# A change to a kernel

A Trainium2 kernel in raw Bass. Each change is traced through the code before it is run; then its result is given, and at the end why.

## The inputs

From the reference program:

~~~python
D_MODEL = 1024
BATCH = 1
SEQ = 512
DEPTH = 1
MEM_LEN = 256
A_HEADS = 8
A_HEAD_DIM = 64
A_WIDTH = A_HEADS * A_HEAD_DIM
MOBA_BLOCK = 256
MOBA_TOPK = 3
Q_BLOCK = 128
G_HEADS = 4
G_WIDTH = D_MODEL - A_WIDTH
G_HEAD_V = G_WIDTH // G_HEADS
G_KEY_WIDTH = G_WIDTH // 2
G_HEAD_K = G_KEY_WIDTH // G_HEADS
G_GATE_RANK = 16
G_GATE_NORM = 16.0
G_CHUNK = 64
MIX_WIDTH = A_WIDTH + G_WIDTH
IN_SPLITS = (A_WIDTH, A_WIDTH, A_WIDTH, G_KEY_WIDTH, G_KEY_WIDTH, G_WIDTH, G_GATE_RANK, G_WIDTH)
IN_COLS = 3 * A_WIDTH + 2 * G_KEY_WIDTH + G_WIDTH + G_GATE_RANK + G_WIDTH
X_HEADS = 4
X_HEAD_DIM = D_MODEL // X_HEADS
D_FF = 4 * D_MODEL
RP_BUCKETS = 32
RP_MAX_DIST = 128
EPS = 1e-6
GMLP_WIDTH = 512
GMLP_GROUPS = 4
GMLP_GROUP_DIM = GMLP_WIDTH // GMLP_GROUPS
CHUNK = 128
ATTN_PATTERNS = ((128, 1), (512, 4), (2048, 16))
N_ATTN_GROUPS = len(ATTN_PATTERNS)
HEADS_PER_GROUP = 4
HEAD_DIM = 128
ATTN_GROUP_WIDTH = HEADS_PER_GROUP * HEAD_DIM
ROPE_DIM = HEAD_DIM // 4
def setup_inputs(seed=0):
    out = dict(first_inputs(seed))
    for name, value in second_inputs(seed + 1).items():
        if name != "x":
            out[name + "_2"] = value
    return out
def setup_inputs(seed=0):
    import zlib
    import numpy as np
    out = dict(_drawn_inputs(seed))
    spreads = {}
    factors = {'norm_xattn': 8.0,
     'norm_mem': 6.001,
     'b_gate_2': 8.0,
     'ln_v_bias_2': 5.854,
     'norm_mlp': 3.855}
    for name, (base, spread) in spreads.items():
        noise = np.random.default_rng([zlib.crc32(name.encode()), seed]).standard_normal(out[name].shape)
        drawn = base * np.exp(spread * noise) if base else spread * noise
        out[name] = __import__('jax').numpy.asarray(drawn.astype(out[name].dtype))
    for name, factor in factors.items():
        out[name] = (out[name] * factor).astype(out[name].dtype)
    return out
~~~

## The kernel

This version passes the check below. Parts that the changes do not touch are left out, as marked.

~~~python
import math
from contextlib import ExitStack
from itertools import chain
import numpy as np
import concourse.bass as bass
from concourse import mybir
F32 = mybir.dt.float32
F32R = mybir.dt.float32r
I32 = mybir.dt.int32
ACT = mybir.ActivationFunctionType
ALU = mybir.AluOpType
AX = mybir.AxisListType
P = 128
T = 512
TT = T // P
D = 1024
KC = D // P
M = 256
MT = M // P
A_HEADS, A_DIM = 8, 64
G_HEADS, G_DK, G_DV, G_RANK = 4, 64, 128, 16
# ... lines 22 to 25 left out
B_HEADS, B_DIM = 4, 128
# ... lines 27 to 30 left out
EPS = 1e-6
# ... lines 32 to 34 left out
WORDS = 1024
# ... lines 36 to 75 left out
class Unit:
    def __init__(self, n, slot, source, load):
        self.n, self.slot, self.source, self.load = n, slot, source, load
class Step:
# ... lines 80 to 86 stand in the diff
        self.rows, self.half, self.bank, self.blk, self.mid = rows, half, bank, blk, mid
        self.first, self.splits = first, splits
        self.ready, self.qk_ready, self.after = ready, qk_ready, after
        self.tiles, self.gains, self.chunks, self.row, self.row_n = tiles, gains, chunks, row, row_n
        self.of = of
        self.fused = fused
        self.units, self.tiles_free, self.held = units, tiles_free, held
        self.roped, self.packed, self.rstd, self.xn, self.hi, self.xrows, self.smax, self.merged = (
            roped, packed, rstd, xn, hi, xrows, smax, merged)
# ... lines 96 to 101 stand in the diff
class Schedule:
    def __init__(self):
        self.items, self.body, self.open = [], None, []
        self.fills, self.counts = [0] * 8, {}
        self.group, self.loaded = 0, []
        self.last_bank = None
        self.n_units, self.slot, self.n_raw, self.n_down = 0, 0, 0, 0
        self.loads, self.raw_units = [], []
        self.mine, self.coming = [], [self.unit(("first", t)) for t in range(4)]
    def fill(self, bank):
        c = [self.fills[bank], 0]
        self.fills[bank] += 1
        if self.body is not None:
            self.open.append((c, ("bank", bank)))
        return c
# ... lines 117 to 121 left out
    def count(self, name, n):
        c = [self.counts.get(name, 0), 0]
        self.counts[name] = c[0] + n
        if self.body is not None:
            self.open.append((c, ("count", name)))
        return c
    def add(self, kind, banks=(), counts=(), **more):
        fields = dict(more)
        for name, n in dict(counts).items():
            fields[name] = self.count(name, n)
        st = Step(kind, list(banks), [self.fill(b) for b in banks], **fields)
        (self.items if self.body is None else self.body).append(st)
        return st
# ... lines 135 to 142 left out
        self.slot = (self.slot + 1) % 8
# ... lines 144 to 177 left out
        elif kind in UNITS:
# ... lines 179 to 182 left out
        self.before = (list(self.fills), dict(self.counts), self.group, self.n_units, self.n_raw, self.n_down)
        self.again = [u.slot for u in self.coming]
    def end_loop(self):
        fills, counts, group, n_units, n_raw, n_down = self.before
# ... lines 187 to 204 left out
        for u, slot in zip(self.coming, self.again):
# ... lines 206 to 208 left out
        self.slot = (self.again[-1] + 1) % 8
# ... lines 210 to 213 left out
        for _ in self.bank_steps(*args, **more):
            pass
    def bank_steps(self, out, major, src, rows=KC, banks=4, halves=1, ready=None, blk=0, mid=None, dst=None, p=None,
# ... lines 217 to 226 left out
        for i in range(steps):
# ... lines 228 to 231 left out
            splits_lo = None
            if by_tile:
                self.early_free = free
                splits = [self.split_of(u, free) for u in (self.coming[0:2] if i == 0 else [])]
                splits_lo = splits[0:1]
# ... lines 237 to 255 left out
            counts = {"up": {"sq": 1}, "mix": {"yg": 1}, "merge": {"hi": 1, "merged": 1}, "rope": {"packed": 1}, "vx": {"hi": 1}}.get(out, {})
# ... lines 257 to 269 left out
            elif fused or pairs:
                together.append(st)
                st.fused = together if together_at else None
                st.first = i < 2
                if together_at:
                    together = []
                if pairs and i == 3:
                    st.tiles_free = (0, 1, 2)
# ... lines 278 to 283 stand in the diff
        for _ in steps:
            pass
        out, self.items = self.items, out
        return out
    def products(self, dst, first=False):
# ... lines 289 to 299 left out
        held = self.count("lo_a", 7)
        for j in range(7):
# ... lines 302 to 309 left out
            yield self.add("product", banks, n=j, dst=dst, first=first, splits=splits,
                           units=[self.placed(self.mine[j])], held=held, of=ends, sum_a=sums, sq=squared)
        self.last_bank = 5
def at(count, turn, plus=0):
    value, growth = count
    if turn is None or growth == 0:
        return value + plus
# ... lines 317 to 322 stand in the diff
SCORES = (3, 4, 5, 6, 7)
SCORE_PLACES = [(0, 3, 0, 0), (1, 3, 2, 0), (0, 2, 1, 0), (1, 2, 3, 0), (0, 1, 4, 0), (1, 0, 3, 3 * P), (0, 0, 1, 3 * P), (1, 1, 4, 2 * P)]
WINDOW = 2 * P
BAND_PLACES = [(0, RADIUS, WINDOW - RADIUS), (1, 0, WINDOW), (2, 0, WINDOW), (3, 0, WINDOW - RADIUS)]
PAIRS = [(j, i) for i in range(TT) for j in range(i)]
def make_schedule():
    s = Schedule()
    s.applied, s.scaled_at, s.rstd_at, s.gained = [None] * TT, [None] * TT, {}, {}
    s.turned, s.added = {}, {}
    def go(steps, n):
        for _ in range(n):
            next(steps, None)
    def scale_rms(src, tt, at_):
        if at_ == "evac":
            at_ = ready()
        return s.add("scale_rms", src=src, n=tt, ready=at_)
    def scale_by(src, tt):
        st = s.add("scale", counts={"rstd": 1, "xn": 1}, src=src, n=tt)
        if tt == 0:
            s.scaled = st.xn
    def scale(src, tt, at_):
        scale_rms(src, tt, at_)
        scale_by(src, tt)
# ... lines 346 to 358 stand in the diff
        s.first_half = sq.sq_sum
    def guard(what, of, cols_of, plus):
        s.added[what] = s.add("guard", counts={"mean": 1}, made=of, chunks=cols_of, half=plus).mean
    def moments(mode, tt, yg=None):
        st = s.add("moments", (), {"rstd": 1}, mode=mode, n=tt, yg=yg, mean=s.added["mix" if mode == "mix" else (mode, tt)])
        s.rstd_at[mode, tt] = st.rstd[0]
    def apply(mode, tt):
        counts = {"final": {"xn": 1}, "mix": {"xrows": 2}, "last": {}}[mode]
        from_psum = mode == "mix"
        st = s.add("apply", (), counts, mode=mode, n=tt, rstd=[s.rstd_at[mode, tt], 0],
                   made=None if from_psum else [s.gained[mode, tt], 0], ready=s.gained[mode, tt] if from_psum else None)
        s.applied[tt] = st.xrows
        s.scaled_at[tt] = st.xn
    def again(tt):
        made = [s.counts.get("sq_sum", 0), 0]
        guard(("again", tt), ("sq_sum", made), (tt, tt + 1), EPS)
        st = s.add("again", (), {"rstd": 1, "sq_sum": 2}, n=tt, xrows=s.applied[tt], mean=s.added["again", tt])
        s.rstd_at["again", tt] = st.rstd[0]
    def gain(tt):
        st = s.add("gain", (), {"xn": 2}, n=tt, rstd=[s.rstd_at["again", tt], 0])
# ... lines 379 to 381 left out
        st = s.add("turn2", (b, b + 1), mode=mode, n=tt, xn=s.scaled_at[tt])
        s.turned[tt] = st
        return filled_by(st)
    def turned(tt, sides=(0, 1), lowered_too=True):
# ... lines 386 to 389 left out
    def lowered(tt, sides=(0, 1)):
# ... lines 391 to 393 left out
        for tt in range(TT):
# ... lines 395 to 398 left out
    def all_out():
        return [(b, s.fills_of(b), 0) for b in range(8)]
# ... lines 401 to 403 left out
        def up(after=None):
# ... lines 405 to 415 left out
        for _ in range(2):
# ... lines 417 to 420 left out
        up(after="fold")
        after_last()
        steps = s.bank_steps("add", "tok", "parts", rows=4, halves=2, dst=dst)
# ... lines 424 to 427 left out
        last(s.bank_steps("add", "tok", "act", rows=4, halves=2, dst=dst, by_tile=True))
    for tt in range(TT):
# ... lines 430 to 458 left out
    for tt in range(MT):
# ... lines 460 to 473 left out
        st = s.add("mem_turn", banks, {"hi": len(chunks)}, chunks=chunks, xn=s.scaled)
# ... lines 475 to 517 left out
    st = s.add("og_turn", (4, 5, 6, 7), {"hi": 4})
# ... lines 519 to 541 left out
    xo = s.ahead(s.bank_steps("add", "tok", "mid", dst="x", blk=0, in_parts=True))
# ... lines 543 to 557 left out
    tile_by_tile(s.bank_steps("add", "tok", "mid", dst="x", blk=1), lambda tt: scale("x", tt, "evac"))
# ... lines 559 to 561 left out
    roped = [None]
    def project(p, halved=None, of=None):
        for dst in ("q", "k"):
# ... lines 565 to 568 left out
        for tt in range(TT):
# ... lines 570 to 585 left out
        of = []
# ... lines 587 to 598 left out
    for p in range(PATTERNS):
# ... lines 600 to 605 left out
        for h in range(B_HEADS):
            go(steps, 1)
            t = s.add("bt_t", t_banks, h=h, p=p, ready=filled_by(qk))
            early = p > 0 and h + 1 < B_HEADS
# ... lines 610 to 645 left out
    first = list(s.bank_steps("mix", "tok", "act", ready=merged_ready, blk=0))
    guard("mix", ("sq_mix", first[-1].yg), (4, 8), EPS)
    steps, turned_at = s.bank_steps("mix", "tok", "act", blk=1), []
    for tt in range(TT):
        st = next(steps)
# ... lines 651 to 666 left out
    of = []
# ... lines 668 to 674 left out
        for tt in range(TT):
# ... lines 676 to 684 left out
def two_blocks(nc, a, out):
    s = make_schedule()
    with ExitStack() as ctx:
        def sem(name):
            return ctx.enter_context(nc.semaphore(name))
# ... lines 690 to 693 left out
        KB = 1024
# ... lines 695 to 705 left out
        w_hi = place("w_hi", "whi", [8, WORDS], F32R)
        w_lo = place("w_lo", "wlo", [8, WORDS], F32R)
        act_hi = place("act_hi", "act", [KC, T], F32R)
        act_lo = place("act_lo", "act", [KC, T], F32R, 16 * KB)
# ... lines 710 to 721 left out
        row = const("row", [D])
        eps = const("eps", [1])
        sumsq = const("sumsq", [16])
        lnv = const("lnv", [16])
        rstd = const("rstd", [16])
# ... lines 727 to 734 left out
        nmax = const("nmax", [A_HEADS, TT])
# ... lines 736 to 791 left out
        sq = place("sq", "v", [4, T])
# ... lines 793 to 804 left out
        slot = lambda name, n, shape, skip=0: place(name, *(("y", shape, F32, 8 * KB * n + skip) if n < 2 else
                                                           ("uv"[n - 2], shape, F32, skip) if n < 4 else
                                                           ("mid", shape, F32, 8 * KB * (n - 4) + skip)))
# ... lines 808 to 824 left out
        waste = place("waste", "mid", [2, D], skip=16 * KB)
        gained = {"final": y, "mix": h_tok, "last": h_tok}
        psum = ctx.enter_context(nc.psum_tensor("banks", [P, 8, 512], F32))
        bias_dram = nc.dram_tensor("bias_dram", [A_HEADS, REL], F32).ap()
        skew_dram = nc.dram_tensor("skew_dram", [A_HEADS, P, REL], F32).ap()
        stat_dram = nc.dram_tensor("stat_dram", [PATTERNS, T, B_HEADS * 2], F32).ap()
        x_dram = nc.dram_tensor("x_dram", [P, TT * D], F32).ap()
        share_dram = nc.dram_tensor("share_dram", [PATTERNS, T * B_HEADS], F32).ap()
        bank_done = [sem(f"bank_done{b}") for b in range(8)]
        bank_free = [sem(f"bank_free{b}") for b in range(8)]
        raw_in = [sem(f"raw_in{n}") for n in range(RAW)]
        first_in = [sem(f"first_in{n}") for n in range(4)]
# ... lines 837 to 842 stand in the diff
        fold_made, parked, x_again = sem("fold_made"), sem("parked"), sem("x_again")
        sq_made = sem("sq_made")
        hi_a, lo_a, sum_a = sem("hi_a"), sem("lo_a"), sem("sum_a")
        rstd_made = sem("rstd_made")
# ... lines 847 to 858 left out
        smax, shares_made, row_scored = sem("smax"), sem("shares_made"), sem("row_scored")
# ... lines 860 to 863 left out
        packed, roped = sem("packed"), sem("roped")
        row_in = sem("row_in")
# ... lines 866 to 871 left out
        merged = sem("merged")
        stored = sem("stored")
        yb_first = sem("yb_first")
        xg_first, xg_last = sem("xg_first"), sem("xg_last")
        row2_in, row3_in = sem("row2_in"), sem("row3_in")
        out_made = sem("out_made")
        sq_mix, sq_sum, mean_made = sem("sq_mix"), sem("sq_sum"), sem("mean_made")
# ... lines 879 to 908 left out
        def col(name, n=0, rows=P):
            return cols[0:rows, COLS[name] + n:COLS[name] + n + 1]
# ... lines 911 to 954 left out
        def _(sp):
# ... lines 956 to 962 left out
            def load(kind, slot, tile, free, turn):
                wait(sp, lo_w, at(free, turn))
                t = at(tile, turn)
                src = a["weights"][t] if isinstance(t, int) else a["weights"][bass.ds(t, 1)].rearrange("o p w -> p (o w)")
                if kind == "raw":
                    sp.dma_start(w_raw[:, slot, :], src).then_inc(raw_in[slot], 16)
                else:
                    sp.dma_start(w_down[:, slot, :], src).then_inc(down_in[slot], 16)
# ... lines 971 to 992 left out
            for tt in range(TT):
                for half in range(2):
                    cols_of = slice(512 * half, 512 * half + 512)
                    sp.wait_ge(out_made, 2 * tt + half + 1)
                    sp.dma_start(out[P * tt:P * tt + P, cols_of], x[:, tt, cols_of]).then_inc(stored, 16)
            sp.wait_ge(stored, 16 * 2 * TT)
        @block.tensor
        def _(pe):
            def product(out_ap, lhs, rhs, start, stop):
                pe.matmul(out_ap, lhs[0], rhs[0], start=start, stop=False)
                pe.matmul(out_ap, lhs[0], rhs[1], start=False, stop=False)
                return pe.matmul(out_ap, lhs[1], rhs[0], start=False, stop=stop)
            def warm(n):
                pe.wait_ge(pad_made, 2)
                for _ in range(n):
                    pe.matmul(psum[:, 7, :], g_both[:, 0, :], g_both[:, 4:8, :].rearrange("q c r -> q (c r)"), start=True, stop=True)
            def begin(bank, count, turn):
                wait(pe, bank_free[bank], at(count, turn))
# ... lines 1011 to 1016 stand in the diff
                if not st.fused:
                    begin(st.bank, st.fill[0], turn)
                if st.after == "yb" and st.half == 0 and st.bank == 0:
                    pe.wait_ge(yb_split, 1)
                for k in range(st.rows):
                    tile = k // 2 + st.half * (st.rows // 2)
                    if (st.first or st.fused) and k % 2 == 0:
                        pe.wait_ge(lo_w, at(st.units[tile][0], turn, 1))
                    if st.rows == 4 and st.out == "add" and st.first and st.half == 0 and k == 0:
                        pe.wait_ge(lo_a, at(st.part, turn))
                    if st.ready is not None:
                        wait_ready(pe, st.ready[k:k + 1], turn)
                    for one in st.fused or (st,):
                        if st.fused and k == 0:
                            begin(one.bank, one.fill[0], turn)
                        mm = contract(one, k, tile)
                        if k == st.rows - 1:
# ... lines 1034 to 1039 stand in the diff
                if st.src == "mid":
                    m = k // 4 if st.mid is None else st.mid
                    act = (mid_hi[m][:, k % 4, :], mid_lo[m][:, k % 4, :])
                elif st.src == "parts":
                    m = ((0, 1), (2, 6))[n // 2][k // 2]
                    act = [x_[:, m, k % 2, n % 2 * P:n % 2 * P + P] for x_ in (a_hi, a_lo)]
                elif st.src == "memT":
# ... lines 1047 to 1063 left out
            def part_of(steps, h, ready, turn):
                pe.wait_ge(lo_w, at(steps[0].units[h][0], turn, 1))
# ... lines 1066 to 1073 left out
            def half_of(steps, side, ready, turn):
                tokens = slice(2 * P * side, 2 * P * side + 2 * P)
                wait_ready(pe, ready, turn)
                for st in steps:
                    if side == 0:
                        begin(st.bank, st.fill[0], turn)
                    for k in range(st.rows):
                        if side == 0 and st.nth == 0 and k % 2 == 0:
                            pe.wait_ge(lo_w, at(st.units[k // 2][0], turn, 1))
# ... lines 1083 to 1087 left out
            def handle(st, turn):
# ... lines 1089 to 1096 left out
                elif k == "turn2":
                    src = h_tok if st.mode == "final" else y
                    for g, b in enumerate(st.banks):
                        if g == 0 or st.mode == "mix":
                            pe.wait_ge(xn_made, at(st.xn, turn, g + 1))
# ... lines 1102 to 1105 left out
                elif k == "product":
                    unit, slot = st.units[0]
                    pe.wait_ge(lo_w, at(unit, turn, 1))
                    pe.wait_ge(lo_a, at(st.held, turn, st.n - 6))
                    for t, b in enumerate(st.banks):
                        begin(b, st.fill[t], turn)
                        for c in range(2):
                            mm = product(psum[:, b, :], [x_[:, st.n, c, t * P:t * P + P] for x_ in (a_hi, a_lo)],
# ... lines 1114 to 1121 stand in the diff
                                pe.wait_ge(ident_in, 16)
# ... lines 1123 to 1136 stand in the diff
                    for c in range(KC):
                        pe.matmul(psum[:, 4, :], g_both[:, c, :], act_hi[:, c, :], start=(c == 0), stop=False)
                        mm = pe.matmul(psum[:, 4, :], g_both[:, c, :], act_lo[:, c, :], start=False, stop=(c == KC - 1))
                    mm.then_inc(bank_done[4], 1)
# ... lines 1141 to 1265 left out
                elif k == "bt_t":
                    blocks, src = blocks_of(st.p), p_b(st)
# ... lines 1268 to 1359 left out
        def _(act):
# ... lines 1361 to 1386 left out
            def gemm(st, turn):
# ... lines 1388 to 1403 left out
                elif st.out == "mix":
# ... lines 1405 to 1407 left out
                    act.activation(waste[:, st.nth // 2, st.nth % 2 * 512:st.nth % 2 * 512 + 512], psum[:, b, :], ACT.Square, scale=D ** -0.5,
                                   accum_out=sumsq[:, 4 + 4 * st.blk + st.nth:5 + 4 * st.blk + st.nth]).then_inc(sq_mix, 1)
# ... lines 1410 to 1437 left out
                elif st.out == "merge":
                    act.wait_ge(merged, at(st.merged, turn, 1))
                    act.activation(act_hi[:, 4 * st.half + b, :], gate[st.half][:, b, :], ACT.Copy).then_inc(hi_made, 1)
            def handle(st, turn):
                k = st.kind
                if k == "start":
                    split(st, turn)
                    if st.n == 1:
                        act.wait_ge(glr_in, 16)
                        act.wait_ge(pad_made, 2)
                        act.activation(g_both[:, :, 0:G_RANK], g_raw[:], ACT.Copy).then_inc(glr_hi, 1)
                        act.activation(g_both[:, :, 2 * G_RANK:3 * G_RANK], g_raw[:], ACT.Copy).then_inc(glr_hi, 1)
                elif k == "gemm":
                    gemm(st, turn)
                elif k == "product":
                    split(st, turn)
                    act.wait_ge(sq_made, at(st.sq, turn))
                    for j in (st.n - 1, st.n) if st.n == 6 else (st.n - 1,):
                        if j >= 0:
                            b, count = st.of[j]
                            act.wait_ge(bank_done[b], at(count, turn))
                            part_hi(st, j, turn)
                elif k == "whole":
                    act.wait_ge(sq_made, at(st.sq, turn))
                    act.wait_ge(lo_a, at(st.held, turn))
                    if st.dst == "parts":
                        act.activation(a_hi[:, 2], sq[:, 0:2, low_], ACT.Copy).then_inc(hi_a, 1)
                    else:
                        for c in range(4):
                            act.activation(act_hi[:, c, :], sq[:, c, :], ACT.Copy).then_inc(hi_a, 1)
                elif k == "split":
                    split(st, turn)
                elif k == "parts":
                    act.wait_ge(sq_made, at(st.sq, turn))
                    for j in range(7):
                        part_hi(st, j, turn)
                elif k == "scale_rms":
                    src, junk = (mem, memn) if st.src == "mem" else (x, y)
# ... lines 1476 to 1481 left out
                        wait_ready(act, st.ready[tt:tt + 1], turn)
                    then(act.activation(junk[:, tt, :], src[:, tt, :], ACT.Square, accum_out=sumsq[:, tt:tt + 1]))
                    rms(slice(tt, tt + 1), D, rstd_made)
                elif k == "rms_x":
# ... lines 1486 to 1491 stand in the diff
                    if st.mode != "final":
                        wait_ready(act, st.ready, turn)
                    else:
                        if st.half == 1:
                            wait_ready(act, st.ready, turn)
                            act.activation(waste[:, 1, :], x[:, tt, :], ACT.Square, scale=D ** -0.5, accum_out=sumsq[:, tt:tt + 1])
                        act.wait_ge((xg_first, xg_last)[st.half], at(st.made, turn, 1))
                    act.activation(waste[:, 0, part], y[:, tt, part], ACT.Square, scale=D ** -0.5, accum_out=halves[st.half]
                                   ).then_inc(sq_sum, 1)
                    act.wait_ge(sq_sum, at(st.sq_sum, turn, 1))
                elif k == "moments":
                    tt = st.n
                    one = lambda t_, n: t_[:, n + tt:n + tt + 1]
                    if st.mode == "mix":
                        act.wait_ge(sq_mix, at(st.yg, turn, 1))
                    act.wait_ge(mean_made, at(st.mean, turn, 1))
# ... lines 1508 to 1512 left out
                    act.activation(one(rstd, 0), one(lnv, 0), ACT.Exp, scale=-0.5).then_inc(rstd_made, 1)
                elif k == "row2":
                    then(act.activation(lnv[:, 4:8], sumsq[:, 0:4], ACT.Ln, bias=eps[:, 0:1]))
                    act.activation(rstd[:, 4:8], lnv[:, 4:8], ACT.Exp, scale=-0.5).then_inc(rstd_made, 1)
                elif k == "again":
                    tt = st.n
                    halves = [sumsq[:, tt:tt + 1], sumsq[:, 12 + tt:13 + tt]]
                    for half in range(2):
                        act.wait_ge(x_rows, at(st.xrows, turn, half + 1))
                        part = slice(512 * half, 512 * half + 512)
                        act.activation(waste[:, 1, part], x[:, tt, part], ACT.Square, scale=D ** -0.5, accum_out=halves[half]
                                       ).then_inc(sq_sum, 1)
                    act.wait_ge(sq_sum, at(st.sq_sum, turn, 2))
                    act.wait_ge(mean_made, at(st.mean, turn, 1))
                    then(act.activation(lnv[:, 4 + tt:5 + tt], halves[1], ACT.Ln, bias=halves[0]))
                    act.activation(rstd[:, 4 + tt:5 + tt], lnv[:, 4 + tt:5 + tt], ACT.Exp, scale=-0.5).then_inc(rstd_made, 1)
                elif k == "turned":
                    g = st.half
                    b = st.of.banks[g]
                    act.wait_ge(bank_done[b], at(st.of.fill[g], turn, 1))
                    act.activation(act_hi[:, 4 * g:4 * g + 4, st.n * P:st.n * P + P], psum[:, b, :].rearrange("q (c t) -> q c t", c=4),
# ... lines 1534 to 1543 stand in the diff
                        act.activation(ex_g[:, pair, :], psum[:, 5 + pair, :], ACT.Abs, bias=col("b_gate", pair)
                                       ).then_inc(gate_abs, 1)
                    act.wait_ge(gate_abs, 2)
                    then(act.activation(ex_g[:], ex_g[:], ACT.Exp, scale=-1.0))
                    act.activation(ex_g[:], ex_g[:], ACT.Ln, bias=1.0).then_inc(gate_log, 1)
                    act.wait_ge(lev_diff, 2)
                    act.activation(ex_g[:], ex_g[:], ACT.Exp, scale=1.0 / G_NORM).then_inc(lev_exp, 1)
                elif k == "level":
                    n = st.n + 2 if st.n < len(LEVELS) else 1
                    if n < len(LEVELS):
                        act.wait_ge(lev_diff, 2 * n + 2)
                        act.activation(ex_g[:], ex_g[:], ACT.Exp, scale=1.0 / G_NORM).then_inc(lev_exp, 1)
                elif k == "farprep":
# ... lines 1557 to 1561 left out
                    act.activation(k_far[:], k_far[:], ACT.Exp, scale=1.0 / G_NORM).then_inc(far_exp, 1)
                elif k == "k_turn":
                    b = st.banks[0]
                    act.wait_ge(bank_done[b], at(st.fill[0], turn, 1))
                    act.activation(k_tok[:, 0:2].rearrange("q j p d -> q (j p d)"), psum[:, b, :], ACT.Copy).then_inc(bank_free[b], 1)
                elif k == "glaout":
                    for i in range(TT):
# ... lines 1569 to 1571 left out
                        act.activation(square_g[:, i % 2, :], psum[:, SIDE[i], :], ACT.Square).then_inc(sq_g, 1)
                        act.wait_ge(ss_g, i + 1)
                        rms(slice(4 * i, 4 * i + 4), G_DV, rstd_g)
                elif k == "mem_turn":
                    act.wait_ge(cols_in, 16)
                    for n, c in enumerate(st.chunks):
                        b = st.banks[n // 2]
                        act.wait_ge(bank_done[b], at(st.fill[n // 2], turn, 1))
                        act.activation(mem_hi[:, c, :], psum[:, b, n % 2 * M:n % 2 * M + M], ACT.Copy, scale=col("norm_mem", c)).then_inc(hi_made, 1)
                elif k == "og_turn":
                    for c, b in enumerate(st.banks):
                        act.wait_ge(bank_done[b], at(st.fill[c], turn, 1))
                    for c, b in enumerate(st.banks):
                        act.activation(mid_hi[1][:, c, :], psum[:, b, :], ACT.Copy, scale=col("g_norm")).then_inc(hi_made, 1)
# ... lines 1586 to 1625 left out
                elif k == "bt_qk":
                    act.wait_ge(smax, at(st.smax, turn, 1))
                    for i in range(TT):
                        if st.p == 0:
                            _, lo, w = BAND_PLACES[i]
# ... lines 1631 to 1633 left out
                        ins = act.activation(p_b(st)[:, p0:p0 + w], psum[:, b, c0:c0 + w], ACT.Exp,
                                             bias=nbias[:, st.h, i:i + 1], scale=B_DIM ** -0.5,
                                             accum_out=mden[:, st.p, i, st.h, 1:2])
# ... lines 1637 to 1661 left out
        def _(dve):
# ... lines 1663 to 1667 left out
            def split(st, turn):
                for n, slot, kind, raw, load, free in st.splits_lo:
                    split_waits(dve, free, turn)
                    dve.wait_ge(hi_w, at(n, turn, 1))
                    dve.tensor_tensor(w_lo[:, slot, :], landed(kind, raw), w_hi[:, slot, :], ALU.subtract).then_inc(lo_w, 1)
# ... lines 1673 to 1689 left out
            def gemm(st, turn):
# ... lines 1691 to 1698 left out
                if plain is not None and not plain[3]:
                    filled()
                    dve.tensor_scalar(plain[0], plain[1], plain[2], None, ALU.mult).then_inc(bank_free[b], 1)
                elif st.out == "vx":
                    part = slice(512 * st.blk, 512 * st.blk + 512)
                    dve.wait_ge(hi_made, at(st.hi, turn, 1))
                    dve.tensor_tensor(vx_lo[:, b, part], psum[:, b, :], vx_hi[:, b, part], ALU.subtract).then_inc(bank_free[b], 1)
# ... lines 1706 to 1712 stand in the diff
                    if st.after == "x_back":
                        dve.wait_ge(x_back[st.nth], 16)
                    part = dst[:, st.nth, col0:col0 + 512]
                    dve.tensor_tensor(part, psum[:, b, :], part, ALU.add).then_inc(bank_free[b], 1)
                elif st.out == "up":
                    dve.wait_ge(bank_free[b], at(st.fill[0], turn, 1))
                    dve.tensor_tensor(sq[:, b, :], sq[:, b, :], sq[:, b, :], ALU.mult).then_inc(sq_made, 1)
                    if st.nth == TT - 1:
                        split(st, turn)
                elif st.out == "rope":
                    dve.wait_ge(packed, at(st.packed, turn, 1))
                    dve.tensor_copy(per_pattern(qk_b[st.dst][st.p][:, b, :], st.p), natural(psum[:, b, :], st.p)).then_inc(bank_free[b], 1)
                elif st.out == "mix":
                    dve.wait_ge(row_in, 16 * 4)
                    dve.wait_ge(sq_mix, at(st.yg, turn, 1))
                    cols_of = slice(512 * st.blk, 512 * st.blk + 512)
                    dve.tensor_tensor(h_tok[:, st.nth, cols_of], psum[:, b, :], row[:, cols_of], ALU.mult).then_inc(bank_free[b], 1)
                elif st.out == "bra":
                    filled()
                    g = gate[st.half][:, b, :]
                    dve.tensor_tensor(g, psum[:, b, :], g, ALU.mult).then_inc(bank_free[b], 1)
                elif st.out == "merge":
# ... lines 1735 to 1737 left out
                    dve.tensor_tensor(ga, ga, gb, ALU.add).then_inc(merged, 1)
                    split(st, turn)
                    if (st.half, b) == (1, TT - 1):
                        dve.wait_ge(hi_made, at(st.hi, turn, 1))
                        dve.tensor_tensor(act_lo[:, 4 + b, :], ga, act_hi[:, 4 + b, :], ALU.subtract).then_inc(bank_free[b], 1)
            def handle(st, turn):
                k = st.kind
                if k == "start":
                    split(st, turn)
                    if st.n == 1:
                        dve.wait_ge(glr_hi, 2)
                        for n in range(2):
                            hi, lo = (slice(k * G_RANK, k * G_RANK + G_RANK) for k in (2 * n, 2 * n + 1))
                            dve.tensor_tensor(g_both[:, :, lo], g_raw[:], g_both[:, :, hi], ALU.subtract).then_inc(glr_lo, 1)
# ... lines 1752 to 1774 left out
                    if st.dst == "y":
                        dve.wait_ge(parked, 16)
                elif k == "scale":
                    src, dst = (mem, memn) if st.src == "mem" else (x, y)
# ... lines 1779 to 1784 stand in the diff
                    src = x if st.mode == "final" else y
                    dve.tensor_tensor(gained[st.mode][:, st.n, 512:D], src[:, st.n, 512:D], row[:, 512:D], ALU.mult).then_inc(xg_last, 1)
                    dve.wait_ge(xg_last, at(st.made, turn, 1))
                elif k == "apply":
                    tt, xg = st.n, gained[st.mode]
                    r = rstd[:, tt:tt + 1]
                    dve.wait_ge(rstd_made, at(st.rstd, turn, 1))
                    if st.mode == "mix":
                        wait_ready(dve, st.ready, turn)
                    else:
                        dve.wait_ge(xg_first, at(st.made, turn, 1))
                    if st.mode == "final":
                        dve.wait_ge(row2_in, 16)
                        dve.scalar_tensor_tensor(h_tok[:, tt, :], xg[:, tt, :], r, row2[:], ALU.mult, ALU.mult).then_inc(xn_made, 1)
                    elif st.mode == "mix":
# ... lines 1800 to 1804 left out
                        dve.wait_ge(x_rows, at(st.xrows, turn, 2))
# ... lines 1806 to 1811 left out
                elif k == "guard":
                    signal, count = st.made
                    dve.wait_ge({"sq_sum": sq_sum, "sq_mix": sq_mix}[signal], at(count, turn, 1))
                    mean = sumsq[:, st.chunks[0]:st.chunks[1]]
                    dve.tensor_scalar(mean, mean, st.half, None, ALU.add).then_inc(mean_made, 1)
                elif k == "gain":
                    tt = st.n
                    dve.wait_ge(rstd_made, at(st.rstd, turn, 1))
                    dve.wait_ge(row3_in, 16)
                    for half in range(2):
                        part = slice(512 * half, 512 * half + 512)
                        dve.scalar_tensor_tensor(y[:, tt, part], x[:, tt, part], rstd[:, 4 + tt:5 + tt], row3[:, part], ALU.mult, ALU.mult
                                                 ).then_inc(xn_made, 1)
                elif k == "lowered":
                    g = st.half
                    b = st.of.banks[g]
                    dve.wait_ge(hi_made, at(st.made, turn, 1))
                    part = (slice(None), slice(4 * g, 4 * g + 4), slice(st.n * P, st.n * P + P))
                    dve.tensor_tensor(act_lo[part], psum[:, b, :].rearrange("q (c t) -> q c t", c=4), act_hi[part], ALU.subtract
# ... lines 1831 to 1840 stand in the diff
                    dve.wait_ge(bias_out, 16)
                    dve.tensor_copy(glr_t[:], psum[0:4 * G_RANK, 4, :]).then_inc(bank_free[4], 1)
                elif k == "gate":
                    for pair in range(2):
                        dve.wait_ge(gate_abs, pair + 1)
                        ins = dve.tensor_scalar(lev[0][:, pair, :], psum[:, 5 + pair, :], col("b_gate", pair), 0.0, ALU.add, ALU.min)
# ... lines 1847 to 2085 left out
        def _(pool):
# ... lines 2087 to 2097 left out
            def handle(st, turn):
# ... lines 2099 to 2178 left out
                elif k == "square" and st.half == 0:
# ... lines 2180 to 2183 left out
                    src = x if st.mode == "final" else y
# ... lines 2185 to 2212 left out
                elif k == "stats":
                    wait_ready(pool, st.ready, turn)
                    src, dst = mden[:, st.p].rearrange("q t h s -> q t (h s)"), stat_dram[st.p]
# ... lines 2216 to 2259 left out
    half = ROPE_DIM // 2
# ... lines 2261 to 2273 left out
def lay_out(inputs):
# ... lines 2275 to 2277 left out
    tiles = []
    for name, r0, rows, c0, n in GROUPS:
# ... lines 2280 to 2307 left out
~~~

## The check

Each version is built for the chip and then run in the instruction-level simulator with its race detector on. The run must end, and the outputs must be finite and agree with the reference within bounds. A version can fail by a data race, a semaphore race, a deadlock, NaN or inf, wrong values, a read of memory that it has not written, or a refusal by the build. The simulator fills memory that was never written with NaN and refuses most reads of bytes that still belong to an earlier tile.

## Change 1, to the kernel above

~~~diff
--- before.py
+++ after.py
@@ -80,7 +80,7 @@
     def __init__(self, kind, banks, fill, *, n=0, h=0, p=None, out=None, major=None, src=None, dst=None, rows=KC,
                  half=0, first=False, splits=(), ready=None, bank=0, blk=0, mid=None,
                  after=None, tiles=TT, gains=(), chunks=(), row=None, row_n=0, qk_ready=None,
-                 of=None, fused=(), units=(), tiles_free=(), held=None, roped=None, packed=None, rstd=None, xn=None, hi=None, xrows=None, smax=None, merged=None, nmax=None, part=None, sum_a=None, sq=None, nth=0, halved=False, mode=None, made=None, splits_lo=None, yg=None, banks_of=(0, TT), mean=None, sq_sum=None):
+                 of=None, fused=(), units=(), tiles_free=(), held=None, roped=None, packed=None, rstd=None, xn=None, hi=None, xrows=None, smax=None, merged=None, nmax=None, part=None, sum_a=None, sq=None, nth=0, halved=False, mode=None, made=None, splits_lo=None, yg=None, banks_of=(0, TT), mean=None, sq_sum=None, early=None, pieces=None):
         self.kind, self.banks, self.fill = kind, banks, fill
         self.n, self.h, self.p = n, h, p
         self.out, self.major, self.src, self.dst = out, major, src, dst
@@ -96,6 +96,7 @@
         self.part, self.sum_a, self.sq = part, sum_a, sq
         self.nth, self.halved, self.mode, self.made = nth, halved, mode, made
         self.yg, self.banks_of = yg, banks_of
+        self.early, self.pieces = early, pieces
         self.mean, self.sq_sum = mean, sq_sum
         self.nmax = nmax
         self.splits_lo = splits if splits_lo is None else splits_lo
@@ -278,6 +279,7 @@
                     self.count("tile_done", 3)
             if i == steps - 1:
                 self.last_bank = bank
+                st.pieces = [(bank, st.fill[0]), (5, self.fill(5))] if by_tile and dst == "y" else None
             yield st
     def ahead(self, steps):
         out, self.items = self.items, []
@@ -317,6 +319,7 @@
     assert value + plus > 0
     return turn * growth + (value + plus)
 SIDE = (4, 5, 6, 7)
+LATE = T - P
 CAUSAL = [(i, k) for i in range(TT) for k in range(i + 1)]
 BAND = [(n // 2, (n + 1) // 2) for n in range(2 * TT - 1)]
 OWN = [(i, i) for i in range(TT)]
@@ -346,13 +349,19 @@
     def transposed(tiles, gains, dst, src, of=None):
         chunks = [4, 5, 6, 7, 0, 1, 2, 3] if src == "mix" else list(range(KC))
         st = s.add("turn", range(KC), {"hi": KC}, tiles=tiles, gains=gains, dst=dst, src=src, chunks=chunks,
-                   ready=all_out() if src == "mix" else None, of=of)
+                   ready=all_out() if src == "mix" else None, of=of,
+                   early=s.count("early", 1) if tiles == TT and of != "opening" else None)
         return [(chunks.index(c), st.fill[chunks.index(c)], 1) for c in range(KC)]
     def norm(gain, dst, tiles=TT, of=None):
         return transposed(tiles, [gain] * KC, dst, s.scaled, of)
     def square(mode, tt, half, st, row_n):
         made = s.count(("xg_first", "xg_last")[half], 1)
         s.gained[mode, tt] = made[0]
+        if st.pieces:
+            guard((mode, tt), ("sq_sum", s.first_half), (4 + tt, 5 + tt), EPS)
+            s.added[mode, tt] = s.add("square", counts={"sq_sum": 2, "mean": 1}, mode=mode, n=tt, half=half, row_n=row_n, made=made,
+                                      pieces=st.pieces).mean
+            return
         sq = s.add("square", counts={"sq_sum": 1}, mode=mode, n=tt, half=half, row_n=row_n, made=made, ready=[(st.bank, st.fill[0], 1)])
         if half == 1:
             guard((mode, tt), ("sq_sum", s.first_half), (4 + tt, 5 + tt), EPS * EPS if mode == "final" else EPS)
@@ -837,6 +846,7 @@
         hi_w = sem("hi_w")
         lo_w = sem("lo_w")
         hi_made = sem("hi_made")
+        tiles_turned, hi_early, lo_early = sem("tiles_turned"), sem("hi_early"), sem("lo_early")
         down_in = [sem(f"down_in{n}") for n in range(4)]
         sum_w = sem("sum_w")
         tile_done = sem("tile_done")
@@ -1011,6 +1021,9 @@
             def gemm(st, turn):
                 if st.fused is None:
                     return
+                if st.pieces:
+                    in_pieces(st, turn)
+                    return
                 if st.halved is not None:
                     half_of(st.fused, 1, st.halved, turn)
                     return
@@ -1034,6 +1047,16 @@
                             mm.then_inc(bank_done[one.bank], 1)
                     if k % 2 == 1 and tile in st.tiles_free:
                         mm.then_inc(tile_done, 1)
+            def in_pieces(st, turn):
+                for piece, (bank, count) in enumerate(st.pieces):
+                    begin(bank, count, turn)
+                    cols_of = slice(2 * P * piece, 2 * P * piece + 2 * P)
+                    for k in range(st.rows):
+                        slot = st.units[k // 2 + st.half * 2][1]
+                        act = [x_[:, k, st.nth * P:st.nth * P + P] for x_ in (act_hi, act_lo)]
+                        w = [x_[:, slot, (k % 2) * 512:(k % 2) * 512 + 512][:, cols_of] for x_ in (w_hi, w_lo)]
+                        mm = product(psum[:, bank, cols_of], act, w, k == 0, k == st.rows - 1)
+                    mm.then_inc(bank_done[bank], 1)
             def contract(st, k, tile, tokens=None):
                 slot = st.units[tile][1]
                 b, n = st.bank, st.nth
@@ -1114,8 +1137,9 @@
                                          [x_[:, slot, c * 512:c * 512 + 512] for x_ in (w_hi, w_lo)], c == 0, c == 1)
                         mm.then_inc(bank_done[b], 1)
                 elif k == "turn":
-                    in_turn = lambda tt: (0, 1, 2, 4, 5, 6, 7, 3) if tt == 0 else range(KC)
-                    for n, tt in [(n, tt) for tt in range(st.tiles) for n in in_turn(tt)]:
+                    last_order = range(KC) if st.early is None else (1, 2, 3, 4, 0, 5, 6, 7) if st.of is None else (1, 2, 3, 4, 5, 6, 0, 7)
+                    in_turn = lambda tt: (0, 1, 2, 4, 5, 6, 7, 3) if tt == 0 else last_order if tt == st.tiles - 1 else range(KC)
+                    for m, n, tt in [(m, n, tt) for tt in range(st.tiles) for m, n in enumerate(in_turn(tt))]:
                         if st.of == "opening" and n == 0:
                             if tt == 0:
                                 warm(12)
@@ -1123,14 +1147,18 @@
                         c = st.chunks[n]
                         if tt == 0:
                             begin(n, st.fill[n], turn)
-                        if n == 0 and st.of in (None, "opening"):
+                        if m == 0 and st.of in (None, "opening"):
                             pe.wait_ge(xn_made, at(st.src, turn, tt + 1))
-                        elif n == 0:
+                        elif m == 0:
                             wait_ready(pe, st.of[tt:tt + 1], turn)
+                        if st.early is not None and (n, tt) == (0, TT - 1):
+                            pe.wait_ge(lo_early, at(st.early, turn, 1))
                         rows = y if st.of in (None, "opening") else x
                         mm = pe.transpose(psum[:, n, tt * P:tt * P + P], rows[:, tt, c * P:c * P + P], ident[:])
                         if tt == st.tiles - 1:
                             mm.then_inc(bank_done[n], 1)
+                        elif st.early is not None and (n, tt) == (0, TT - 2):
+                            mm.then_inc(tiles_turned, 1)
                 elif k == "glr":
                     begin(4, st.fill[0], turn)
                     pe.wait_ge(glr_lo, 2)
@@ -1486,6 +1514,15 @@
                     for tt in range(TT):
                         then(act.activation(waste[:, 0, :], x[:, tt, :], ACT.Square, accum_out=sumsq[:, tt:tt + 1]))
                     rms(slice(0, TT), D, rstd_made)
+                elif k == "square" and st.pieces:
+                    tt = st.n
+                    for piece, at_col in enumerate((12 + tt, 8 + tt)):
+                        bank, count = st.pieces[piece]
+                        part = slice(512 + 2 * P * piece, 512 + 2 * P * piece + 2 * P)
+                        act.wait_ge(bank_free[bank], at(count, turn, 1))
+                        act.activation(waste[:, 0, part], y[:, tt, part], ACT.Square, scale=D ** -0.5, accum_out=sumsq[:, at_col:at_col + 1]
+                                       ).then_inc(sq_sum, 1)
+                    act.wait_ge(sq_sum, at(st.sq_sum, turn, 2))
                 elif k == "square":
                     tt, part = st.n, slice(512 * st.half, 512 * st.half + 512)
                     halves = [sumsq[:, 4 + tt:5 + tt], sumsq[:, 8 + tt:9 + tt]]
@@ -1534,10 +1571,14 @@
                                    ACT.Copy).then_inc(hi_made, 1)
                 elif k == "turn":
                     act.wait_ge(cols_in, 16)
+                    for n_c, c in enumerate(st.chunks[0:1] if st.early is not None else ()):
+                        act.wait_ge(tiles_turned, at(st.early, turn, n_c + 1))
+                        act.activation(act_hi[:, c, 0:LATE], psum[:, n_c, 0:LATE], ACT.Copy, scale=col(st.gains[c], c)).then_inc(hi_early, 1)
                     for n_c, c in enumerate(st.chunks):
                         b, n = n_c, P * st.tiles
+                        n0 = LATE if st.early is not None and n_c == 0 else 0
                         wait(act, bank_done[b], at(st.fill[n_c], turn, 1))
-                        act.activation(act_hi[:, c, :], psum[:, b, 0:n], ACT.Copy, scale=col(st.gains[c], c)).then_inc(hi_made, 1)
+                        act.activation(act_hi[:, c, n0:n], psum[:, b, n0:n], ACT.Copy, scale=col(st.gains[c], c)).then_inc(hi_made, 1)
                 elif k == "gate":
                     for pair in range(2):
                         act.wait_ge(bank_done[5 + pair], at(st.fill[pair], turn, 1))
@@ -1706,7 +1747,7 @@
                 elif st.out == "rg":
                     dve.wait_ge(sig_made, b + 1)
                     dve.tensor_tensor(sg[:, b, :], psum[:, b, :], sg[:, b, :], ALU.mult).then_inc(bank_free[b], 1)
-                elif st.out == "add":
+                elif st.out == "add" and not st.pieces:
                     filled()
                     dst = {"x": x, "y": y}[st.dst]
                     col0 = 512 * (st.half if st.rows == 4 else st.blk)
@@ -1779,6 +1820,23 @@
                     tt = st.n
                     dve.wait_ge(rstd_made, at(st.rstd, turn, 1))
                     dve.tensor_scalar(dst[:, tt, :], src[:, tt, :], rstd[:, tt:tt + 1], None, ALU.mult).then_inc(xn_made, 1)
+                elif k == "square" and st.pieces:
+                    tt = st.n
+                    dve.wait_ge(row_in, 16 * st.row_n)
+                    for piece, (bank, count) in enumerate(st.pieces):
+                        part = slice(512 + 2 * P * piece, 512 + 2 * P * piece + 2 * P)
+                        dve.wait_ge(bank_done[bank], at(count, turn, 1))
+                        dve.tensor_tensor(y[:, tt, part], psum[:, bank, 2 * P * piece:2 * P * piece + 2 * P], y[:, tt, part], ALU.add
+                                          ).then_inc(bank_free[bank], 1)
+                        dve.wait_ge(bank_free[bank], at(count, turn, 1))
+                        h = dve.tensor_tensor(gained[st.mode][:, tt, part], y[:, tt, part], row[:, part], ALU.mult)
+                        if piece == 0:
+                            dve.wait_ge(sq_sum, at(st.sq_sum, turn, 1))
+                            dve.wait_ge(mean_made, at(st.mean, turn))
+                            dve.tensor_tensor(sumsq[:, 4 + tt:5 + tt], sumsq[:, 4 + tt:5 + tt], sumsq[:, 12 + tt:13 + tt], ALU.add
+                                              ).then_inc(mean_made, 1)
+                    h.then_inc(xg_last, 1)
+                    dve.wait_ge(xg_last, at(st.made, turn, 1))
                 elif k == "square" and st.half == 1:
                     wait_ready(dve, st.ready, turn)
                     dve.wait_ge(row_in, 16 * st.row_n)
@@ -1831,10 +1889,16 @@
                                       ).then_inc(bank_free[b], 1)
                 elif k == "turn":
                     dve.wait_ge(cols_in, 16)
+                    if st.early is not None:
+                        c = st.chunks[0]
+                        dve.wait_ge(hi_early, at(st.early, turn, 1))
+                        dve.scalar_tensor_tensor(act_lo[:, c, 0:LATE], psum[:, 0, 0:LATE], col(st.gains[c], c), act_hi[:, c, 0:LATE],
+                                                 ALU.mult, ALU.subtract).then_inc(lo_early, 1)
                     for n_c, c in enumerate(st.chunks):
                         b, n = n_c, P * st.tiles
+                        n0 = LATE if st.early is not None and n_c == 0 else 0
                         dve.wait_ge(hi_made, at(st.hi, turn, n_c + 1))
-                        dve.scalar_tensor_tensor(act_lo[:, c, :], psum[:, b, 0:n], col(st.gains[c], c), act_hi[:, c, :], ALU.mult,
+                        dve.scalar_tensor_tensor(act_lo[:, c, n0:n], psum[:, b, n0:n], col(st.gains[c], c), act_hi[:, c, n0:n], ALU.mult,
                                                  ALU.subtract).then_inc(bank_free[b], 1)
                 elif k == "glr":
                     dve.wait_ge(bank_done[4], at(st.fill[0], turn, 1))
~~~

### Trace

1. The hunks in order:
 - `Step` gains `early` and `pieces`.
 - `bank_steps` gives its last step, under `by_tile and dst == "y"`, `pieces = [(bank, st.fill[0]), (5, self.fill(5))]`.
 - `LATE = T - P` = 384.
 - `transposed` counts `early`. `square` branches on `st.pieces`, with the guard first and counts sq_sum 2, mean 1.
 - Semaphores `tiles_turned`, `hi_early`, `lo_early` are added.
 - PE: `in_pieces`, a new last-tile order in "turn", a `lo_early` wait, a `tiles_turned` increment.
 - ACT: "square" in two pieces into sumsq columns 12+tt and 8+tt, and an early copy of chunk 0.
 - DVE: "add" skips pieces, "square" evacuates them, and "turn" gets an early part.

2. Shapes in `in_pieces`. Piece 0 takes columns 0:256 into the step's own bank; piece 1 takes 256:512 into bank 5. Both use `psum[:, bank, cols_of]`, 256 fp32 inside one 2 KiB bank. `k` runs 0..3, and `act_hi[:, k, ...]` suits the four chunks that "whole" writes. The slot is `st.units[k // 2 + st.half * 2][1]`; `gemm` has `tile = k // 2 + st.half * (st.rows // 2)`, with rows 4 the same number. Start at k=0 and stop at k=3 give each bank its own group.

3. Which waits did the old path take that `in_pieces` skips? `lo_w` is awaited only for `st.first or st.fused`, so a plain last step took none; earlier PE steps took it for the same units. `lo_a` belongs to half 0, k 0. Whether the last step is fused, carries `ready` or frees tiles depends on lines 257 to 277, partly left out. The call prints neither `ready` nor pairs.

4. Bank accounting. Each piece does `begin(bank, count, turn)`, one `bank_done`, one DVE `bank_free`. `self.fill(5)` advances the schedule's count by one, so `all_out` and later fills stay right. What if the last bank is itself 5? Then piece 1's `begin` would wait for the DVE's release of piece 0, which needs nothing from piece 1, so that case would not hang either.

5. Is a `bank_free` missing or doubled? DVE `gemm` now tests `st.out == "add" and not st.pieces`; no later printed arm matches "add". The evacuation comes in "square" instead: wait `bank_done`, then `y[:, tt, part] = psum + y` with part 512:768, then 768:1024. The one PSUM input is legal. The wait on `bank_free` before `y` is read again closes the same-engine read-after-write.

6. Sum-of-squares values. Let the half-0 count be s. The guard waits sq_sum s+1, adds EPS to sumsq[4+tt] and makes mean_made m+1. The piece step's sq_sum starts at s+1 and its mean at m+1.
 ACT waits `bank_free` of piece 0, squares 512:768 into column 12+tt and raises sq_sum to s+2. DVE waits `at(st.sq_sum, turn, 1)` = s+2 and `at(st.mean, turn)` = m+1, adds column 12+tt into 4+tt, and raises mean to m+2.
 ACT's second piece goes to 8+tt, sq_sum s+3, and its final wait is plus 2 = s+3. "moments" takes `s.added[mode, tt]`, so it waits m+2. First half, EPS, quarter and quarter: every part counted once.

7. Does the guard's constant change? It was `EPS * EPS if mode == "final" else EPS`; "square" reads `x` for final and `y` otherwise, while pieces require dst "y". So EPS is the value that branch had.

8. Could column 12+tt (15 for tile 3) still be live? "again" writes it on ACT and reads it there in `Ln` after a `sq_sum` wait; that `Ln` is issued through `then`, which waits for it, and the new writer is also ACT, behind that wait. DVE's read follows s+2. No overlap remains.

9. Does a cycle arise in the piece step? DVE does piece 0, then waits ACT's first square, which needs only piece 0's `bank_free`. PE's piece 1 needs bank 5 free from an earlier evacuation. ACT's second square then needs DVE's piece 1, which follows the satisfied wait. No cycle.

10. `h.then_inc(xg_last, 1)` sits on the piece-1 product alone. The Trainium skill states that the VectorE queue is strict FIFO and that the next op does not start until the pipe empties unless not held, but it also warns that this is no visibility fence. Between the two products DVE waits on its own piece-1 `bank_free`, an increment by an instruction after the first product, and `dve.wait_ge(xg_last, ...)` follows. Both target `h_tok` columns that are disjoint, with no partial read between. Other loops in the kernel also keep only the last `ins`.

11. The "turn" order. For tt=0: (0,1,2,4,5,6,7,3), eight `begin`s. tt=1 and 2 use 0..7. For tt=3, `of` None: 1,2,3,4,0,5,6,7; otherwise 1,2,3,4,5,6,0,7. Every bank gets all four tiles, and `m == 0` keeps the tile's input wait on the first transpose, n=1 at tt=3. "opening" has early None and `range(KC)`.

12. The early copy. At (n, tt) = (0, 2) PE raises `tiles_turned`; bank 0 then holds columns 0:384. ACT reads 0:384 and writes `act_hi[:, c, 0:384]`, raising `hi_early`. DVE reads bank 0 only after `hi_early`, and raises `lo_early`. PE writes bank 0 columns 384:512 after `pe.wait_ge(lo_early, ...)`. Bank conflict? The three accesses are chained. ACT's late read of 384:512 follows `bank_done[0]`, DVE's follows `hi_made`.

13. Could the early write to `act_hi` overtake an older PE reader? Matmuls complete in program order by the Trainium skill, and the increment is on a transpose behind all earlier products. Older readers on other engines through an alias of "act" lie in lines left out.

14. Could PE's `lo_early` wait hang? It needs ACT and DVE to reach this step; their earlier items include scale for tile 3, which PE's own tile-3 wait already required. Nothing in the early part waits for tile 3. Counts per turn: one each on the three semaphores, all waited at value+1. `hi_made` still rises by eight and `bank_free[0]` by one, and consumers see both slices through DVE's late `bank_free`.

15. Weighing: the riskiest new access is PE's write of the last tile into bank 0 just after two engines read that bank; `pe.wait_ge(lo_early, at(st.early, turn, 1))` closes it. The remaining doubt lies in left-out lines: the fusing in `bank_steps`, aliases of "act", and what stands between the last gemm and its "square". No printed line yields a fault, so a pass is the forecast.

Verdict before the run: it passes the check (chance of passing: 80 in 100).

### Result

The version passed the check. It also gave the right result on a Trainium2 chip.

## Why change 1 passed

A near version failed with a data race:

~~~text
PsumBankConflict: PSUM bank conflict (core 0): Activation READ(banks) and the earlier PE WRITE(banks) both use PSUM bank 0, partitions 0-31, and nothing orders them: the earlier instruction is PE instruction #1536 and engine Activation is only synchronized with PE instructions through #1528.
Prior Instruction I-2519 :  PE Matmult wait:S[bank_free3]>=16 out=[dt.float32@banks_set+384:[[4096, 128], [1, 128]]] in=[dt.float32@ident_61_set:[[128, 128], [1, 128]], dt.float32@x_tok_49_set+3072:[[4096, 128], [1, 128]]] start_tensor_calc=True stop_tensor_calc=True is_transpose=True tile_size=(128, 128) tile_position=(0, 0)  update:S[bank_done0]++1
[cut]
~~~

From that version to this one (the hunks that bear on the fault; 4 others are left out):

~~~diff
--- before.py
+++ after.py
@@ -280,5 +280,5 @@
             if i == steps - 1:
                 self.last_bank = bank
-                st.pieces = by_tile and dst == "y"
+                st.pieces = [(bank, st.fill[0]), (5, self.fill(5))] if by_tile and dst == "y" else None
             yield st
     def ahead(self, steps):
@@ -351,5 +351,5 @@
         st = s.add("turn", range(KC), {"hi": KC}, tiles=tiles, gains=gains, dst=dst, src=src, chunks=chunks,
                    ready=all_out() if src == "mix" else None, of=of,
-                   early=s.count("early", 2) if tiles == TT and of != "opening" else None)
+                   early=s.count("early", 1) if tiles == TT and of != "opening" else None)
         return [(chunks.index(c), st.fill[chunks.index(c)], 1) for c in range(KC)]
     def norm(gain, dst, tiles=TT, of=None):
@@ -847,5 +847,5 @@
         lo_w = sem("lo_w")
         hi_made = sem("hi_made")
-        tiles_turned, hi_early = sem("tiles_turned"), sem("hi_early")
+        tiles_turned, hi_early, lo_early = sem("tiles_turned"), sem("hi_early"), sem("lo_early")
         down_in = [sem(f"down_in{n}") for n in range(4)]
         sum_w = sem("sum_w")
@@ -1049,6 +1049,6 @@
                         mm.then_inc(tile_done, 1)
             def in_pieces(st, turn):
-                begin(st.bank, st.fill[0], turn)
-                for piece in range(2):
+                for piece, (bank, count) in enumerate(st.pieces):
+                    begin(bank, count, turn)
                     cols_of = slice(2 * P * piece, 2 * P * piece + 2 * P)
                     for k in range(st.rows):
@@ -1056,6 +1056,6 @@
                         act = [x_[:, k, st.nth * P:st.nth * P + P] for x_ in (act_hi, act_lo)]
                         w = [x_[:, slot, (k % 2) * 512:(k % 2) * 512 + 512][:, cols_of] for x_ in (w_hi, w_lo)]
-                        mm = product(psum[:, st.bank, cols_of], act, w, k == 0, k == st.rows - 1)
-                    mm.then_inc(bank_done[st.bank], 1)
+                        mm = product(psum[:, bank, cols_of], act, w, k == 0, k == st.rows - 1)
+                    mm.then_inc(bank_done[bank], 1)
             def contract(st, k, tile, tokens=None):
                 slot = st.units[tile][1]
@@ -1138,6 +1138,7 @@
                         mm.then_inc(bank_done[b], 1)
                 elif k == "turn":
-                    in_turn = lambda tt: (0, 1, 2, 4, 5, 6, 7, 3) if tt == 0 else range(KC)
-                    for n, tt in [(n, tt) for tt in range(st.tiles) for n in in_turn(tt)]:
+                    last_order = range(KC) if st.early is None else (1, 2, 3, 4, 0, 5, 6, 7) if st.of is None else (1, 2, 3, 4, 5, 6, 0, 7)
+                    in_turn = lambda tt: (0, 1, 2, 4, 5, 6, 7, 3) if tt == 0 else last_order if tt == st.tiles - 1 else range(KC)
+                    for m, n, tt in [(m, n, tt) for tt in range(st.tiles) for m, n in enumerate(in_turn(tt))]:
                         if st.of == "opening" and n == 0:
                             if tt == 0:
@@ -1147,13 +1148,15 @@
                         if tt == 0:
                             begin(n, st.fill[n], turn)
-                        if n == 0 and st.of in (None, "opening"):
+                        if m == 0 and st.of in (None, "opening"):
                             pe.wait_ge(xn_made, at(st.src, turn, tt + 1))
-                        elif n == 0:
+                        elif m == 0:
                             wait_ready(pe, st.of[tt:tt + 1], turn)
+                        if st.early is not None and (n, tt) == (0, TT - 1):
+                            pe.wait_ge(lo_early, at(st.early, turn, 1))
                         rows = y if st.of in (None, "opening") else x
                         mm = pe.transpose(psum[:, n, tt * P:tt * P + P], rows[:, tt, c * P:c * P + P], ident[:])
                         if tt == st.tiles - 1:
                             mm.then_inc(bank_done[n], 1)
-                        elif tt == st.tiles - 2 and n < 2 and st.early is not None:
+                        elif st.early is not None and (n, tt) == (0, TT - 2):
                             mm.then_inc(tiles_turned, 1)
                 elif k == "glr":
@@ -1569,10 +1572,10 @@
                 elif k == "turn":
                     act.wait_ge(cols_in, 16)
-                    for n_c, c in enumerate(st.chunks[0:2] if st.early is not None else ()):
+                    for n_c, c in enumerate(st.chunks[0:1] if st.early is not None else ()):
                         act.wait_ge(tiles_turned, at(st.early, turn, n_c + 1))
                         act.activation(act_hi[:, c, 0:LATE], psum[:, n_c, 0:LATE], ACT.Copy, scale=col(st.gains[c], c)).then_inc(hi_early, 1)
                     for n_c, c in enumerate(st.chunks):
                         b, n = n_c, P * st.tiles
-                        n0 = LATE if st.early is not None and n_c < 2 else 0
+                        n0 = LATE if st.early is not None and n_c == 0 else 0
                         wait(act, bank_done[b], at(st.fill[n_c], turn, 1))
                         act.activation(act_hi[:, c, n0:n], psum[:, b, n0:n], ACT.Copy, scale=col(st.gains[c], c)).then_inc(hi_made, 1)
@@ -1892,6 +1894,5 @@
                         dve.wait_ge(hi_early, at(st.early, turn, 1))
                         dve.scalar_tensor_tensor(act_lo[:, c, 0:LATE], psum[:, 0, 0:LATE], col(st.gains[c], c), act_hi[:, c, 0:LATE],
-                                                 ALU.mult, ALU.subtract)
-                        dve.wait_ge(hi_early, at(st.early, turn, 2))
+                                                 ALU.mult, ALU.subtract).then_inc(lo_early, 1)
                     for n_c, c in enumerate(st.chunks):
                         b, n = n_c, P * st.tiles
~~~

The easiest place to break is PSUM bank 0 in the "turn" step. ACT and DVE read columns 0:384 early, while PE still has the last tile to write into columns 384:512 of the same bank. The Trainium skill's PSUM page decides it: two engines on one bank and quadrant collide even at disjoint columns.

The near version did exactly that. The named PE write goes to offset 384 of bank 0 from `x_tok` offset 3072, which is n=0 of tile 3. ACT was synchronized through #1528, and #1536 is eight later. With the old order 0 to 7, that makes #1528 the n=0 transpose of tile 2, the first of the two raising `tiles_turned`. The Activation read is the early copy: the late copy of bank 0 waits for `bank_done[0]`, which #1536 itself raises, so it would be synchronized through #1536.

This version chains the accesses. `tiles_turned` releases ACT, `hi_early` releases DVE, and DVE's early read now carries `.then_inc(lo_early, 1)`. PE takes `pe.wait_ge(lo_early, at(st.early, turn, 1))` before that transpose. Moving n=0 later in `last_order` gives the wait time to be met; the wait is what orders the accesses. Only one chunk is now early, so one count suffices.

The near version also put both gemm pieces in one bank, where PE's second piece could meet DVE's evacuation of the first. Bank 5 separates them. That hazard was not run to a message.

The trace in hindsight. The forecast was right. Step 12 decided it, following bank 0 from `tiles_turned` through `hi_early` and `lo_early` to PE's last write; step 15 named that same access as riskiest.

Step 14 is false for turns with `of` set: "scale for tile 3, which PE's own tile-3 wait already required". There the wait is `wait_ready(pe, st.of[tt:tt + 1], turn)`, on the bank releases in `st.of`; the near message shows `bank_free3`. The words hold only where `of` is None.

The semaphore recounts in step 6 (s+1, s+2, s+3 and m+1, m+2) agree with the code. Steps 3 and 13 rested on left-out lines: the unit waits skipped by `in_pieces`, and older readers of `act_hi`. The pass settles both for the simulated run.

To carry over. When a change lets ACT or DVE read a PSUM bank before PE has finished filling it, look for a wait on PE, ahead of its next write to that bank, that the last early reader raises. Disjoint columns do not replace it.
